# A change to a kernel

A Trainium2 kernel in Tile. Each change is traced through the code before it is run; then its result is given, and at the end why.

## The inputs

From the reference program:

~~~python
D_MODEL = 1024
BATCH = 1
SEQ = 512
DEPTH = 2
N_EVEN = (DEPTH + 1) // 2
N_ODD = DEPTH // 2
LRU_WIDTH = D_MODEL // 2
LRU_HEADS = 8
LRU_HEAD_DIM = LRU_WIDTH // LRU_HEADS
LRU_CONV = 4
LRU_C = 8.0
LRU_MIN_RAD = 0.9
LRU_MAX_RAD = 0.999
SC_WIDTH = D_MODEL // 2
SC_CONV = 3
EVEN_IN = 2 * LRU_WIDTH + 3 * SC_WIDTH
SGU_WIDTH = D_MODEL // 2
SGU_HEADS = 8
SGU_HEAD_DIM = SGU_WIDTH // SGU_HEADS
CHUNK = 128
FOX_HEADS = 8
FOX_HEAD_DIM = 64
FOX_WIDTH = FOX_HEADS * FOX_HEAD_DIM
Q_BLOCK = 128
ODD_IN = 2 * SGU_WIDTH + 3 * FOX_WIDTH + FOX_HEADS
D_FF = 2816
FFN_CONV = 3
EPS = 1e-6
DEPTH_2 = 1
GRID_W = 64
CTX_LEN = 256
N_MOD = 6
GDN_HEADS = 8
GDN_DK = 128
GDN_DV = 128
GDN_CONV = 5
GDN_CHUNK = 64
DT_MIN = 0.001
DT_MAX = 0.1
GDN_QKV_W = GDN_HEADS * (2 * GDN_DK + GDN_DV)
MLA_HEADS = 8
MLA_Q_LORA = 384
MLA_KV_LORA = 256
MLA_NOPE = 128
MLA_ROPE = 64
MLA_V = 128
MLA_QK = MLA_NOPE + MLA_ROPE
ROPE_THETA = 10000.0
ROPE_AXIS = MLA_ROPE // 2
ROPE_FREQS = ROPE_AXIS // 2
def setup_inputs(seed=0):
    out = dict(first_inputs(seed))
    for name, value in second_inputs(seed + 1).items():
        if name != "x":
            out[name + "_2"] = value
    return out
def setup_inputs(seed=0):
    import zlib
    import numpy as np
    out = dict(_drawn_inputs(seed))
    spreads = {}
    factors = {'lru_ba': 7.205,
     'lru_bx': 4.539,
     'sgu_norm': 5.094,
     'fox_bf': 4.632,
     'ctx_2': 3.003,
     'b_mod_2': 4.4,
     'norm_attn_2': 8.0,
     'norm_mlp_2': 27.013,
     'gdn_out_norm_2': 21.507,
     'mla_q_a_norm_2': 22.512,
     'mla_kv_a_norm_2': 28.595,
     'q_norm_2': 8.0,
     'k_norm_2': 21.948}
    for name, (base, spread) in spreads.items():
        noise = np.random.default_rng([zlib.crc32(name.encode()), seed]).standard_normal(out[name].shape)
        drawn = base * np.exp(spread * noise) if base else spread * noise
        out[name] = jnp.asarray(drawn.astype(out[name].dtype))
    for name, factor in factors.items():
        out[name] = (out[name] * factor).astype(out[name].dtype)
    return out
~~~

## The kernel

This version passes the check below. Parts that the changes do not touch are left out, as marked.

~~~python
from contextlib import ExitStack, contextmanager
import numpy as np
import concourse.bass as bass
import concourse.tile as tile
from concourse import mybir
F32 = mybir.dt.float32
F32R = mybir.dt.float32r
BF16 = mybir.dt.bfloat16
AF = mybir.ActivationFunctionType
ALU = mybir.AluOpType
AX = mybir.AxisListType
PSUM = bass.MemoryType.PSUM
T = 512
D = 1024
KD = D // 128
FF = 2816
EPS = 1e-6
ALIGN = 256
class AlignedPool:
    def __init__(self, main, small, bufs):
        self.main, self.small, self.bufs, self.sizes = main, small, bufs, {}
    def tile(self, shape, dt, **kw):
        n = 2 if dt is BF16 else 4
        for m in shape[1:]:
            n *= m
        if n % ALIGN == 0:
            return self.main.tile(shape, dt, **kw)
        tag = kw.setdefault("tag", kw["name"])
        bufs, size = self.sizes.get(tag, (0, 0))
        self.sizes[tag] = max(bufs, kw.get("bufs") or self.bufs), max(size, -(-n // 32) * 32)
        return self.small.tile(shape, dt, **kw)
# ... lines 32 to 36 left out
def aligned(tc, name, bufs, last=False, **kw):
# ... lines 38 to 45 left out
    else:
        with tc.tile_pool(name=name, bufs=bufs, **kw) as main, tc.tile_pool(name=f"{name}_s", bufs=bufs, **kw) as small:
# ... lines 48 to 51 left out
class Ctx:
    def __init__(self, tc, stack, A):
        self.tc, self.nc, self.A = tc, tc.nc, A
        e = lambda name, bufs, **kw: stack.enter_context(aligned(tc, name, bufs, **kw))
        for side, n in (("left", 32), ("right", 56)):
            stack.enter_context(tc.tile_pool(name=side, bufs=1, side=side)).tile([128, n], F32, name=side)
        self.const = e("const", 1)
        self.lo_n = 0
        self.wp = e("wp", 2)
        self.tmp = self.mm = self.aux = None
    def pool(self, name, bufs=1, **kw):
        return aligned(self.tc, name, bufs, **kw)
    @contextmanager
    def stage(self, name, mm=4, aux=4, **more):
        with ExitStack() as st:
            e = lambda n, bufs, **kw: st.enter_context(self.pool(f"{name}_{n}", bufs, **kw))
            old = self.tmp, self.mm, self.aux
            self.tmp = e("tmp", 2)
            self.mm = e("mm", mm, space=PSUM)
            self.aux = e("aux", aux, space=PSUM) if aux else None
            self.more = {k: e(k, n, space=PSUM) for k, n in more.items()}
            yield
            self.tmp, self.mm, self.aux = old
    def load(self, name, shape, pool=None, src=None, dt=F32):
        t = (pool or self.const).tile(shape, dt, name=f"c_{name}", tag=f"c_{name}")
        self.nc.sync.dma_start(t, self.A[name] if src is None else src)
        return t
    def split(self, y, hi, lo, eng="v"):
        self.nc.scalar.copy(hi, y)
        (self.nc.vector if eng == "v" else self.nc.gpsimd).tensor_sub(lo, y, hi.bitcast(F32))
    def wload(self, src, cols):
        raw = self.wp.tile([128, cols], F32, tag="wraw", bufs=3, name="wraw")
        self.nc.sync.dma_start(raw, src)
        return raw
    def wsplit(self, raw, cols, pool_share=0.0):
        hi = self.wp.tile([128, cols], F32R, tag="whi", bufs=2, name="whi")
        lo = self.wp.tile([128, cols], F32R, tag="wlo", bufs=2, name="wlo")
        self.lo_n += pool_share
        eng = "v"
        if self.lo_n >= 1.0:
            self.lo_n -= 1.0
            eng = "p"
        with self.tc.high_priority():
            self.split(raw, hi, lo, eng)
        return hi, lo
    def mm3(self, ps, ws, xs):
        mm = self.nc.tensor.matmul
        for k, ((wh, _), (xh, xl)) in enumerate(zip(ws, xs)):
            mm(ps, wh, xh, start=k == 0, stop=False)
            mm(ps, wh, xl, start=False, stop=False)
        for k, ((_, wl), (xh, _)) in enumerate(zip(ws, xs)):
            mm(ps, wl, xh, start=False, stop=k == len(ws) - 1)
    def psum(self, tag="mm", n=512):
        return self.mm.tile([128, n], F32, tag=tag, name=tag)
    def halved(self, gain, n=KD):
        gm = self.tmp.tile([128, n], F32, tag="gm", name="gm")
        self.nc.vector.tensor_scalar_mul(gm, gain, -0.5)
        return gm
    def newton_rsqrt(self, ps, eps, n=512, out=None, t1=None):
        nc = self.nc
        y0 = self.tmp.tile([128, n], F32, tag="nr0", bufs=1, name="nr0") if out is None else out
        nc.scalar.activation(y0, ps, AF.Abs_reciprocal_sqrt, bias=eps)
        t1 = self.tmp.tile([128, n], F32, tag="nr1", bufs=1, name="nr1") if t1 is None else t1
        nc.vector.scalar_tensor_tensor(t1, ps, eps, y0, ALU.add, ALU.mult)
        nc.vector.tensor_mul(t1, t1, y0)
        nc.vector.scalar_tensor_tensor(y0, t1, 3.0, y0, ALU.subtract, ALU.mult)
        return y0
def constants(g):
    nc = g.nc
    new = lambda name, shape, dt=F32: g.const.tile(shape, dt, name=name)
# ... lines 122 to 125 left out
    g.mean_w = {n: filled(f"mean{n}", 1.0 / n) for n in (1024, 384, 256, 128)}
    g.ones = filled("ones", 1.0)
    g.eps = filled("eps_t", EPS, (128, 1))
    g.ident = g.load("c_ident", [128, 128])
    g.tri = g.load("c_tri", [128, 128])
    g.before = new("before", [128, 128])
    g.after = new("after", [128, 128])
# ... lines 133 to 141 left out
    nc.vector.tensor_scalar_mul(g.mask_after, g.after, -1.0e30)
class Residual:
    def __init__(self, g, hp, xp=None):
# ... lines 145 to 166 stand in the diff
            self.xh, self.xl, self.u = [], [], None
        hi = self.xp.tile([128, T], F32R, tag=f"xh{k}", name=f"xh{k}")
        lo = self.xp.tile([128, T], F32R, tag=f"xl{k}", name=f"xl{k}")
        gain = self.gain[:, k:k + 1]
        nc.scalar.activation(hi, self.t[k], AF.Copy, scale=gain)
        nc.vector.scalar_tensor_tensor(lo, self.t[k], gain, hi.bitcast(F32), ALU.mult, ALU.subtract)
# ... lines 173 to 176 left out
    def rstd(self, tag="nr"):
        g = self.g
        ps = g.aux.tile([128, T], F32, tag="aux", name="ssum")
        g.nc.tensor.matmul(ps, g.mean_w[D], self.acc, start=True, stop=True)
        u = self.hp.tile([128, T], F32, tag="hu", name="hu")
        return g.newton_rsqrt(ps, g.eps, out=u)
# ... lines 183 to 189 left out
def normalised(g, pool, tiles, u, gain, shift=None, n=T, tag="x"):
    nc = g.nc
    gm = g.halved(gain, len(tiles))
    xh, xl = [], []
    for k, t in enumerate(tiles):
        y = g.tmp.tile([128, n], F32, tag="xn", name="xn")
        nc.vector.scalar_tensor_tensor(y, t, gm[:, k:k + 1], u, ALU.mult, ALU.mult)
        hi = pool.tile([128, n], F32R, tag=f"{tag}h{k}", name=f"{tag}h{k}")
        lo = pool.tile([128, n], F32R, tag=f"{tag}l{k}", name=f"{tag}l{k}")
        if shift is None:
            g.split(y, hi, lo, "p" if k % 2 else "v")
        else:
            nc.scalar.activation(hi, y, AF.Identity, bias=shift[:, k:k + 1])
            nc.vector.scalar_tensor_tensor(lo, y, shift[:, k:k + 1], hi.bitcast(F32), ALU.add, ALU.subtract)
        xh.append(hi)
        xl.append(lo)
    return xh, xl
def linear(g, src, xh, xl, kt=KD, ncol=128, n=T, share=0.0, parts=None):
    wh, wl = parts or g.wsplit(g.wload(src, kt * ncol), kt * ncol, share)
    ps = g.psum()[:ncol, :n]
# ... lines 210 to 215 stand in the diff
    def step(self):
        self.due += self.rate
        while self.due >= 1.0:
            self.due -= 1.0
            next(self.work, None)
    def finish(self):
        for _ in self.work:
            pass
def step(filler):
# ... lines 225 to 231 stand in the diff
        cw = g.load(f"ffn_cw{layer}", [128, 3, 2 * NT], sp, src=A["ffn_conv_w"][layer])
        cb = g.load(f"ffn_cb{layer}", [128, 2 * NT], sp, src=A["ffn_conv_b"][layer])
        xh, xl = h.xh, h.xl
        def hidden(j, last):
# ... lines 236 to 249 left out
            lo = sp.tile([128, T], F32R, tag="hidl", bufs=7, name="hidl")
            g.split(ys[0], hi, lo, "v" if last else "p")
            return hi, lo
        tiles = {}
        for part, (j0, j1) in enumerate(FF_PARTS):
            for j in range(j0, min(j1 + 1, NT)):
                if j not in tiles:
                    tiles[j] = hidden(j, j == j1 - 1)
# ... lines 258 to 263 stand in the diff
                if part == len(FF_PARTS) - 1:
                    if next_gain is None:
                        h.final(n)
                    else:
                        h.ready(n)
                step(filler)
def mixer_out(g, h, name, yh, yl, n, k0=0, k1=KD):
    ps = linear(g, g.A[name][n, :, k0 * 128:k1 * 128], yh[k0:k1], yl[k0:k1], k1 - k0, share=0.3)
# ... lines 272 to 292 left out
def even_mixer_in(g, h, next_gain, parts, sp):
    nc, A = g.nc, g.A
    xh, xl = h.xh, h.xl
    first = [linear(g, None, xh, xl, parts=p) for p in parts]
# ... lines 297 to 324 left out
    xa, gates = [], []
# ... lines 326 to 328 left out
        nc.scalar.activation(x, p, AF.Identity, bias=lcb[:, t:t + 1], scale=lcw[:, 3, t:t + 1])
# ... lines 330 to 340 left out
            ps = g.aux.tile([128, T], F32, tag="aux", name="lgate")
# ... lines 342 to 350 left out
        nc.scalar.activation(a, r, AF.Exp, scale=sp8[:, 1, t:t + 1])
        nc.scalar.activation(r, r, AF.Tanh, scale=sp8[:, 0, t:t + 1])
        sq = g.tmp.tile([128, T], F32, tag="sq", name="sq")
# ... lines 354 to 367 left out
        nc.scalar.activation(y, x, AF.Identity, bias=scb[:, t:t + 1], scale=scw[:, 2, t:t + 1])
# ... lines 369 to 373 left out
    h.gain = next_gain
# ... lines 375 to 377 left out
def token_major(g, slabs, kt, xh, xl, nblk=4):
    ps = [g.psum(), g.psum(), g.more["op"].tile([128, 512], F32, tag="op", name="op"),
          g.aux.tile([128, 512], F32, tag="aux", name="aux")][:nblk]
    for k2 in range(kt // 2):
        raw = g.wload(slabs[k2], 1024)
        wh, wl = g.wsplit(raw, 1024, 0.3)
        mm = g.nc.tensor.matmul
# ... lines 385 to 392 left out
def small_rsqrt(g, v, shape, tag):
    nc = g.nc
    y = g.tmp.tile(shape, F32, tag=tag + "y", name=tag + "y")
    t = g.tmp.tile(shape, F32, tag=tag + "t", name=tag + "t")
    nc.scalar.activation(y, v, AF.Sqrt)
    nc.vector.reciprocal(y, y)
    nc.vector.tensor_mul(t, y, y)
    nc.vector.tensor_mul(t, t, v)
    nc.vector.tensor_scalar(t, t, -0.5, 1.5, ALU.mult, ALU.add)
    nc.vector.tensor_mul(v, y, t)
def odd_mixer(g, h, next_gain):
    A, nc = g.A, g.nc
# ... lines 405 to 412 left out
            ps = g.aux.tile([128, 4], F32, tag="aux", name="rtp")
# ... lines 414 to 419 left out
        h.gain = next_gain
# ... lines 421 to 424 left out
    nc, A = g.nc, g.A
    bf = g.load("fox_bf", [16, 1], sp)
    rank = g.load("c_rank", [16, 3], sp)
    new = lambda tag, dt=F32: sp.tile([16, T], dt, name=tag)
# ... lines 429 to 435 left out
    hi = new("fch", F32R)
    nc.scalar.copy(hi, c)
    hi = hi.bitcast(F32)
# ... lines 439 to 441 left out
    for p, part in ((64, hi), (96, c)):
# ... lines 443 to 445 left out
    nc, A = g.nc, g.A
# ... lines 447 to 455 left out
        sq = g.tmp.tile([128, 8, 64], F32, tag="sq", name="sq")
# ... lines 457 to 468 left out
            ps = g.aux.tile([128, 2, 256], F32, tag="aux", name="smix")
# ... lines 470 to 481 left out
    nc, A = g.nc, g.A
    mm = nc.tensor.matmul
    sel = g.load("c_sel", [128, 8], sp)
    new = lambda tag, bufs, n=T, dt=F32R: sp.tile([128, n], dt, tag=tag, bufs=bufs, name=tag)
    vh, vl = [], []
    for b, p in enumerate(token_major(g, A["m1_v"], KD, h.xh, h.xl)):
        hi, lo = new("fvh", 4), new("fvl", 4)
        nc.scalar.activation(hi, p, AF.Copy, scale=rt[:, b:b + 1])
# ... lines 490 to 493 left out
    for pair in PT:
# ... lines 495 to 500 left out
        q, k = (h.apply_rstd(g.tmp.tile([128, T], F32, tag="sq", name="fqk"), linear(g, A[w][t], h.xh, h.xl, share=0.3))
                for w in ("m1_q", "m1_k"))
        res = []
# ... lines 504 to 522 left out
            s = g.aux.tile([128, T], F32, tag="aux", name="fs")
# ... lines 524 to 557 left out
def mod_vectors(g, sp, mods):
    nc, A = g.nc, g.A
# ... lines 560 to 568 left out
    for j in range(48):
# ... lines 570 to 573 left out
        nc.vector.tensor_tensor_reduce(w, w, sc[0], 1.0, 0.0, ALU.mult, ALU.add, accum_out=mods[0][:, j:j + 1])
        if j == 15:
            nc.vector.tensor_add(mods[1], mods[1], bm[:, :16])
        yield
    nc.vector.tensor_add(mods[0], mods[0], bm)
def modulation(g, pool, norm, mods, i, tag):
# ... lines 580 to 591 stand in the diff
    for c in range(nch):
        nc.tensor.transpose(tp[:, c], raw[:, c * 128:(c + 1) * 128], g.ident[:32, :32])
    beta = out.tile([128, nch, 16], F32, name=f"beta{tag}")
# ... lines 595 to 607 left out
    sums = g.aux.tile([128, 3, 2, nch, 8], F32, tag="aux", name="gsum")
# ... lines 609 to 614 left out
def decay_operands(g, sp, out, gt, nch, tag):
    nc = g.nc
    n8, n = nch * 8, nch * 128
    half, ind = g.load("c_halves", [128, 2], sp), g.load("c_ind", [64, 4], sp)
    ps = g.aux.tile([n8, 2, 129], F32, tag="aux", name="gmid")
    res = []
    for d in range(2):
        new = lambda name, k: out.tile([128, k], F32R, name=f"{name}{d}{tag}")
        L, M, R = new("dL", 128), new("dM", 1), new("dR", n)
        mid = g.tmp.tile([128, 128], F32, tag="xn", name="mid")
# ... lines 625 to 628 left out
        for t, src, sign in ((L, ps[:, d, :128], -1.0), (M, ps[:, d, 128:], 1.0)):
# ... lines 630 to 634 left out
        p2 = g.aux.tile([8, n], F32, tag="aux", name="grow")
# ... lines 636 to 639 left out
        t = g.tmp.tile([8, n], F32R, tag="sq", name="grh")
# ... lines 641 to 645 left out
def conv_silu(g, ps, y, cw, idx):
    nc = g.nc
    n = y.shape[-1]
    nc.scalar.activation(y, ps, AF.Copy, scale=cw[:, 2, idx:idx + 1])
    for i, s in ((1, -1), (3, 1), (0, -2), (4, 2)):
        o, v = (slice(-s, n), slice(0, n + s)) if s < 0 else (slice(0, n - s), slice(s, n))
        nc.vector.scalar_tensor_tensor(y[:, o], ps[:, v], cw[:, i, idx:idx + 1], y[:, o], ALU.mult, ALU.add)
    nc.scalar.activation(y, y, AF.Silu)
def bc(ap, shape, axis=2):
    return ap.unsqueeze(axis).to_broadcast(shape)
class Gdn:
    def __init__(self, g, pools, cw, states, xh, xl, nch, gates, bufs, eng):
        self.g, self.outp, self.sp, self.brief = g, *pools
# ... lines 659 to 669 stand in the diff
        for c in range(self.nch):
            self.g.nc.tensor.transpose(tp[:, c], src[:, c * 128:(c + 1) * 128], self.g.ident)
        return tp
# ... lines 673 to 678 left out
    def keys(self, heads, keep_decay):
        g, nc, nch, new = self.g, self.g.nc, self.nch, self.new
        beta, _, (_, ops) = self.gates
        nh, sh = len(heads), [128, self.nch, 128]
        mm = nc.tensor.matmul
# ... lines 684 to 690 left out
        for hh, hd in enumerate(heads):
            tp = self.transposed(self.proj(1, hd, r["kT"][:, hh]))
            nc.scalar.copy(r["kt"][:, hh], tp)
            sq = g.tmp.tile(sh, F32, tag="sq", name="sq")
# ... lines 695 to 705 left out
        for hh, hd in enumerate(heads):
# ... lines 707 to 709 left out
                ps = g.aux.tile(sh, F32, tag="aux", name="gdec")
# ... lines 711 to 715 left out
            kk = g.aux.tile(sh, F32, tag="aux", name="gkk")
# ... lines 717 to 720 left out
                t = g.tmp.tile(sh, F32, tag="xn", name="kkd")
# ... lines 722 to 727 left out
        for hh, hd in enumerate(r["heads"]):
# ... lines 729 to 731 left out
        g, nc, nch, new = self.g, self.g.nc, self.nch, self.new
        nh, n, sh = len(r["heads"]), self.nch * 128, [128, self.nch, 128]
        mm = nc.tensor.matmul
        r["qT"] = self.outp.tile([128, nh, n], F32, tag="qT", bufs=1, name="qT")
# ... lines 736 to 739 left out
        for hh, hd in enumerate(r["heads"]):
# ... lines 741 to 743 left out
                ps = g.aux.tile([128, n], F32, tag="aux", name="gegc")
                mm(ps, left[d][:, hh], ops[d][2], start=True, stop=True)
                eg = g.tmp.tile([128, n], F32, tag="sq", name="eg")
                nc.scalar.activation(eg, ps, AF.Exp)
                nc.vector.tensor_mul(r["qd"][d][:, hh], r["qT"][:, hh], eg)
            kk = g.aux.tile(sh, F32, tag="aux", name="gqk")
# ... lines 750 to 754 left out
    def brief_tile(self, tag, shape, bufs=1):
# ... lines 756 to 771 left out
        new = self.brief_tile
# ... lines 773 to 780 left out
        tmp = new("slvT", [128, 256])
# ... lines 782 to 790 left out
        g, nc, new = self.g, self.g.nc, self.brief_tile
        B = r["B"]
# ... lines 793 to 800 left out
        mm = nc.tensor.matmul
        nb = min(nu, 4)
        batches = [slice(nb * i, nb * i + nb) for i in range(nu // nb)]
        bank = lambda: g.aux.tile([128, nb, 128], F32, tag="aux", name="ginv")
# ... lines 805 to 828 left out
    def chain(self, r, zero_state, keep_state):
        g, sp, nc, S = self.g, self.sp, self.g.nc, self.S
        heads, nch = r["heads"], self.nch
        nh, h0 = len(heads), heads[0]
        ex = self.gates[1]
        Y, mm = r["Y"], nc.tensor.matmul
# ... lines 835 to 838 left out
        for step in range(nch):
            for d in range(2):
                c = step if d == 0 else nch - 1 - step
                first = zero_state and step == 0
# ... lines 843 to 845 left out
                    ps = g.aux.tile(sh, F32, tag="aux", name="gks")
# ... lines 847 to 850 left out
                ps = g.aux.tile(sh, F32, tag="aux", name="gvn")
# ... lines 852 to 872 left out
    def gated_output(self, r, o, sz, wn, eps):
        g, nc = self.g, self.g.nc
        for hh in range(len(o)):
            a, b = (g.tmp.tile([128, T], F32, tag=t, bufs=n, name="osq") for t, n in ((("sq", 2),) * 2, (("nr0", 1), ("nr1", 1)))[hh])
            nc.scalar.activation(a, o[hh], AF.Square)
            nc.scalar.activation(b, r["qT"][:, hh], AF.Square, scale=0.128)
            nc.vector.tensor_add(a, a, b)
            ps = g.aux.tile([128, T], F32, tag="aux", name="oss")
            nc.tensor.matmul(ps, g.mean_w[128], a, start=True, stop=True)
# ... lines 882 to 890 stand in the diff
        t = room[k]
        nc.scalar.copy(t, p)
        if k == 0:
            nc.scalar.activation(acc, t, AF.Square)
        else:
            sq = g.tmp.tile([128, n], F32, tag="sq", name="sq")
# ... lines 897 to 904 stand in the diff
        nc.vector.scalar_tensor_tensor(t, t, gm[:, k:k + 1], u, ALU.mult, ALU.mult)
        out(k, t)
def split_tile(g, pool, y, n, tag, eng="p"):
    hi = pool.tile([128, n], F32R, tag=f"{tag}h", name=f"{tag}h")
# ... lines 909 to 919 stand in the diff
        self.S = [states.tile([128, 8, 128], F32, name=f"S{d}") for d in range(2)]
    def run(self, sp):
        g = self.g
        nc, A = g.nc, g.A
        n = 256
        norm = g.load("norm_attn_2", [128, KD], sp)
        cw = g.load("conv_qkv_2", [128, 5, 24], sp)
        ts = []
        acc = sp.tile([128, n], F32, tag="vt", name="cacc")
        for k, tag in enumerate(("kT", "kt", "vf", "B0", "B1", "Xs0", "Xs1", "Xt0")):
# ... lines 930 to 933 left out
            else:
                sq = g.tmp.tile([128, n], F32, tag="sq", name="sq")
                nc.scalar.activation(sq, t, AF.Square)
                nc.vector.tensor_add(acc, acc, sq)
            ts.append(t)
            yield
        ps = g.aux.tile([128, n], F32, tag="aux", name="cms")
        nc.tensor.matmul(ps, g.mean_w[D], acc, start=True, stop=True)
        u = g.newton_rsqrt(ps, g.eps, n)
# ... lines 943 to 949 stand in the diff
        rs = []
        for i in range(4):
            r = gdn.keys([2 * i, 2 * i + 1], False)
            rs.append(r)
            yield
            gdn.diagonal(r, E, gdn.blocks((4 * i, 4 * i + 4), 16))
# ... lines 956 to 962 left out
        for i, r in enumerate(rs):
            gdn.values(r)
            r["B"], r["kT"], r["kt"] = [gdn.new(f"B{d}", [128, 4, 128]) for d in range(2)], gdn.new("kT", [128, 2, n]), gdn.new("kt", [128, 2, 2, 128])
            for k, t in enumerate((*r["B"], r["kT"], r["kt"])):
                self.away.get(4 * i + k, t)
            yield
            for _ in gdn.inverses(r, E, gdn.blocks((4 * i, 4 * i + 4), 16)):
                yield
# ... lines 971 to 981 stand in the diff
    return {2: lambda: t, 3: lambda: t.rearrange("p a b -> p (a b)"), 4: lambda: t.rearrange("p a b c -> p (a b c)")}[len(t.shape)]()
class Scratch:
    def __init__(self, g, pool, name, n=KD):
        self.g, self.d = g, pool.tile([n, 128, T], F32, name=name)
    def put(self, k, t):
        self.g.nc.sync.dma_start(self.d[k], flat(t))
    def get(self, k, t):
        self.g.nc.sync.dma_start(flat(t), self.d[k])
def delta_rule(g, xh, xl, S, y, sg, lat):
    nc, A = g.nc, g.A
    with g.stage("gdn", mm=3, aux=3, ops=2), g.pool("gdno") as outp, g.pool("gdnp") as sp, g.pool("gdnb") as brief:
        cw = g.load("conv_qkv_2", [128, 5, 24], sp)
        wn = g.load("gdn_out_norm_2", [128, 1], outp)
# ... lines 995 to 1002 stand in the diff
                ps = linear(g, A["w_gate"][j], xh, xl, share=0.0)
                if j == 15:
                    nc.scalar.copy(t, ps)
# ... lines 1006 to 1010 left out
        def solve(r):
# ... lines 1012 to 1014 left out
            for _ in gdn.substitution(E):
                pass
            inv = gdn.inverses(r, E, place)
            next(inv)
            return inv
        def fills(n):
# ... lines 1021 to 1027 stand in the diff
            r = nxt
            if hd < 6:
                nxt = gdn.keys([hd + 2, hd + 3], True)
            gdn.values(r)
            gdn.queries(r)
# ... lines 1033 to 1035 left out
            for _ in inv:
                pass
            o = gdn.chain(r, False, False)
            gdn.gated_output(r, o, sz, wn, eps)
            if hd < 6:
                inv = solve(nxt)
# ... lines 1042 to 1061 stand in the diff
            for i in range(KD):
                t = new("min", F32, 3, pool)
                src.get(i, t)
                hi.append(new(f"{tag}h{i}", F32R, 1, pool))
                lo.append(new(f"{tag}l{i}", F32R, 1, pool))
# ... lines 1067 to 1076 left out
        mh, ml = [], []
        for i in range(KD):
            a = new("sgi", bufs=3)
            sg[1].get(i, a)
            nc.vector.tensor_mul(a, a, linear(g, A["w_branch_mla_2"][i], oh, ol))
            nc.vector.tensor_add(m1[i], m1[i], a)
# ... lines 1083 to 1094 stand in the diff
    nc, A = g.nc, g.A
    mm = nc.tensor.matmul
    NK = 768
    home = {**dict.fromkeys(("vh", "vl", "pth", "ptl", "ot", "mp", "mst", "rqk", "krl"), late), **dict.fromkeys(
        ("kt", "knh", "knl", "krh", "qnh", "qnl", "qr"), keys), **dict.fromkeys(
# ... lines 1100 to 1107 left out
    parts = []
# ... lines 1109 to 1112 left out
    qn, qr, kn, kr, halves, rot = [g.load(n, sh, mid) for n, sh in LATENT_CONSTS]
# ... lines 1114 to 1117 left out
    cq, kv = list(zip(*parts[:3])), (list(zip(*parts[3:])), krx)
    SEG = ((0, 256, ctx_kv), (256, 512, kv))
    with g.stage("mla", mm=2, aux=0, sps=2, tps=2):
# ... lines 1121 to 1134 left out
        sq = new("ksq", [128, NK])
# ... lines 1136 to 1272 left out
        def run(gen, n=1):
            for _ in range(n):
                res = next(gen)
            return res
        cur = run(prepare(0), 7)
        for hp in range(4):
            (qk, v), nxt = cur, prepare(hp + 1) if hp < 3 else None
            halves_of = (h for hh in range(2) for h in attend(hp, hh, *v, *qk))
            for c in "pppapapappa":
                if c == "a":
                    run(halves_of)
# ... lines 1284 to 1297 stand in the diff
            hi = sp.tile([128, T], F32R, tag="mhh", bufs=9, name="mhh")
            lo = sp.tile([128, T], F32R, tag="mhl", bufs=9, name="mhl")
            g.split(t, hi, lo, "v" if last else "p")
            return hi, lo
        tiles = {}
        for part, (j0, j1) in enumerate(MLP_PARTS):
            for j in range(j0, min(j1 + 1, MLP_PARTS[-1][1])):
                if j not in tiles:
                    tiles[j] = hidden(j, j == j1 - 1)
            hh, hl = zip(*(tiles[j] for j in range(j0, j1)))
            for n in range(KD):
                ps = linear(g, A[f"w_mlp_out_{part}"][n], hh, hl, j1 - j0, share=0.3)
                nc.vector.scalar_tensor_tensor(h.t[n], ps, mods[0][:, 40 + n:41 + n], h.t[n], ALU.mult, ALU.add)
# ... lines 1311 to 1324 stand in the diff
def cols(v):
    return np.swapaxes(v.reshape(*v.shape[:-1], -1, 128), -1, -2)
def moving(w, n=512):
    k = w.shape[0]
    return w.reshape(k // 256, 2, 128, n).transpose(0, 2, 1, 3).reshape(k // 256, 128, 2 * n)
def slab(w):
    k, m = w.shape
    return w.reshape(k // 128, 128, m).transpose(1, 0, 2).reshape(128, -1)
def rows(v):
    return np.broadcast_to(v.reshape(1, -1), (128, v.size))
def layout(inp):
# ... lines 1336 to 1358 left out
    B["w_mod_2"] = inp["w_mod_2"][0].T.reshape(48, 128, D)
    for n in ("b_mod_2", "norm_attn_2", "norm_mlp_2", "mla_q_a_norm_2", "mla_kv_a_norm_2", "gdn_out_norm_2"):
        B[n] = cols(inp[n][0])
    w = inp["w_in_2"][0]
    o = np.cumsum([0, 3072, 1024, 32, 384, 256, 64, 2048])
# ... lines 1364 to 1370 stand in the diff
    B["w_uq_2"] = np.stack([tiles_of(uq[:, i]).transpose(1, 0, 2).reshape(128, 1152) for i in range(4)])
    ukv = inp["w_ukv_2"][0].reshape(256, 4, 2, 256)
    kk = [tiles_of(ukv[:, i, :, :128].reshape(256, 256)).transpose(1, 0, 2).reshape(128, 512) for i in range(4)]
    vv = [slab(ukv[:, i, :, 128:].reshape(256, 256)) for i in range(4)]
    B["w_ukv_2"] = np.stack([np.concatenate(p, 1) for p in zip(kk, vv)])
# ... lines 1376 to 1404 left out
def first_block(g, h, mods):
    gains = [g.load("gain0", [128, KD], src=g.A["mix0_norm"])]
    h.gain = gains[0]
    with g.pool("in", bufs=2) as p:
        g.tmp = p
        raw = [g.wload(g.A["mix0_w_in"][i], D) for i in range(2)]
        parts = [g.wsplit(w, D) for w in raw]
# ... lines 1412 to 1415 left out
    gains += [g.load(f"gain{i + 1}", [128, KD], src=src) for i, src in enumerate(
        (g.A["ffn_norm"][0], g.A["mix1_norm"], g.A["ffn_norm"][1]))]
    even_mixer(g, h, gains[1], parts)
    with g.pool("mod") as p:
        filler = Paced(mod_vectors(g, p, mods), 0.42)
# ... lines 1421 to 1474 stand in the diff
    arrays = layout({k: np.asarray(v) for k, v in inputs.items()})
    nc = bacc.Bacc("TRN2", target_bir_lowering=False, num_devices=1)
    A = {n: nc.dram_tensor(n, a.shape, mybir.dt.from_np(a.dtype), kind="ExternalInput").ap() for n, a in arrays.items()}
    out = nc.dram_tensor("out", (D, T), F32, kind="ExternalOutput").ap()
# ... lines 1479 to 1482 left out
~~~

## The check

Each version is built for the chip and then run in the instruction-level simulator with its race detector on. The run must end, and the outputs must be finite and agree with the reference within bounds. A version can fail by a data race, a semaphore race, a deadlock, NaN or inf, wrong values, a read of memory that it has not written, or a refusal by the build. The simulator fills memory that was never written with NaN and refuses most reads of bytes that still belong to an earlier tile. Tile gives a tile its slot at its first write; tiles of one tag take their slots in the order in which the code first writes them, while other ready work may be reordered; a deadlock over slots is found when the kernel is built.

## Change 1, to the kernel above

~~~diff
--- before.py
+++ after.py
@@ -145,22 +145,27 @@
         self.g, self.hp, self.xp = g, hp, xp
         self.t = [hp.tile([128, T], F32, tag=f"h{k}", name=f"h{k}") for k in range(KD)]
         self.gain = None
-    def squares(self, k, gain=None, tag="hacc", pool=None):
+    def squares(self, k, gain=None, tag="hacc", pool=None, q=slice(0, T)):
         g = self.g
         scale = 1.0 if gain is None else gain[:, k:k + 1]
         if k == 0:
             acc = (pool or self.hp).tile([128, T], F32, tag=tag, name=tag)
             g.nc.scalar.activation(acc, self.t[0], AF.Square, scale=scale)
             return acc
-        sq = g.tmp.tile([128, T], F32, tag="sq", name="sq")
-        g.nc.scalar.activation(sq, self.t[k], AF.Square, scale=scale)
+        sq = g.tmp.tile([128, T], F32, tag="sq", name="sq")[:, q]
+        g.nc.scalar.activation(sq, self.t[k][:, q], AF.Square, scale=scale)
         return sq
-    def add_squares(self, k):
-        sq = self.squares(k)
+    def add_squares(self, k, q=slice(0, T)):
+        sq = self.squares(k, q=q)
         if k == 0:
             self.acc = sq
         else:
-            self.g.nc.vector.tensor_add(self.acc, self.acc, sq)
+            self.g.nc.vector.tensor_add(self.acc[:, q], self.acc[:, q], sq)
+    def half_rstd(self, half, acc, u, t1, eps):
+        q = slice(half * 256, half * 256 + 256)
+        ps = self.g.psum()[:, :256]
+        self.g.nc.tensor.matmul(ps, self.g.mean_w[D], acc[:, q], start=True, stop=True)
+        return self.g.newton_rsqrt(ps, eps, out=u[:, q], t1=t1[:, q])
     def ready(self, k, squares=True):
         nc = self.g.nc
         if k == 0:
@@ -210,6 +215,47 @@
     cs = [slice(k * ncol, (k + 1) * ncol) for k in range(kt)]
     g.mm3(ps, [(wh[:, c], wl[:, c]) for c in cs], list(zip(xh, xl))[:kt])
     return ps
+def in_halves(g, srcs, xh, xl, kt, done, share=0.0):
+    parts = [g.wsplit(g.wload(src, kt * 128), kt * 128, share) for src in srcs]
+    for half in range(2):
+        q = slice(half * 256, half * 256 + 256)
+        for i, (wh, wl) in enumerate(parts):
+            ps = g.psum()[:, :256]
+            cs = [slice(k * 128, (k + 1) * 128) for k in range(kt)]
+            g.mm3(ps, [(wh[:, c], wl[:, c]) for c in cs], [(h[:, q], l[:, q]) for h, l in zip(xh[:kt], xl[:kt])])
+            done(i, q, ps)
+            yield
+def side_by_side(g, slabs, xh, xl, halves=False):
+    mm = g.nc.tensor.matmul
+    parts = [(g.wsplit(g.wload(src, KD * n), KD * n), n) for src, n in slabs]
+    out = [g.psum()[:n] for _, n in slabs]
+    for q in (slice(0, 256), slice(256, 512)) if halves else (slice(0, T),):
+        for k in range(KD):
+            for ((wh, wl), n), ps in zip(parts, out):
+                c = slice(k * n, (k + 1) * n)
+                mm(ps[:, q], wh[:, c], xh[k][:, q], start=k == 0, stop=False)
+                mm(ps[:, q], wl[:, c], xh[k][:, q], start=False, stop=False)
+    for ((wh, _), n), ps in zip(parts, out):
+        for k in range(KD):
+            mm(ps, wh[:, k * n:(k + 1) * n], xl[k], start=False, stop=k == KD - 1)
+    return out
+class Arriving:
+    def __init__(self, g, pool, tiles, gain, shift, room, tag="x"):
+        self.g, self.tiles, self.shift, self.room, self.y = g, tiles, shift, room, {}
+        self.gm = g.halved(gain, len(tiles))
+        new = lambda part, k: pool.tile([128, T], F32R, tag=f"{tag}{part}{k}", name=f"{tag}{part}{k}")
+        self.xh, self.xl = ([new(part, k) for k in range(len(tiles))] for part in "hl")
+    def high(self, half, u):
+        nc, q = self.g.nc, slice(half * 256, half * 256 + 256)
+        for k, t in enumerate(self.tiles):
+            y = self.y[half, k] = self.room(k, half)
+            nc.vector.scalar_tensor_tensor(y, t[:, q], self.gm[:, k:k + 1], u, ALU.mult, ALU.mult)
+            nc.scalar.activation(self.xh[k][:, q], y, AF.Identity, bias=self.shift[:, k:k + 1])
+    def low(self, half):
+        q = slice(half * 256, half * 256 + 256)
+        for k in range(len(self.tiles)):
+            self.g.nc.vector.scalar_tensor_tensor(self.xl[k][:, q], self.y[half, k], self.shift[:, k:k + 1],
+                                                  self.xh[k][:, q].bitcast(F32), ALU.add, ALU.subtract)
 class Paced:
     def __init__(self, work, rate):
         self.work, self.rate, self.due = work, rate, 0.0
@@ -225,7 +271,7 @@
     if filler is not None:
         filler.step()
 FF_PARTS = ((0, 6), (6, 12), (12, 17), (17, 22))
-def ffn(g, h, layer, next_gain, filler=None, share=0.3):
+def ffn(g, h, layer, next_gain, filler=None, share=0.3, ending=None):
     with g.stage("ffn"), g.pool("ffn", last=True) as sp:
         nc, A = g.nc, g.A
         NT = FF // 128
@@ -258,6 +304,14 @@
             hh, hl = zip(*(tiles[j] for j in range(j0, j1)))
             h.gain = next_gain
             for n in range(KD):
+                if ending is not None and part == len(FF_PARTS) - 1 and n == KD - 2:
+                    def done(i, q, ps):
+                        t = h.t[n + i][:, q]
+                        with g.tc.high_priority():
+                            nc.vector.tensor_add(t, t, ps)
+                        h.final(n + i, q)
+                    ending(sp, in_halves(g, [A[f"ffn_down{part}"][layer, n + i] for i in range(2)], hh, hl, j1 - j0, done))
+                    break
                 ps = linear(g, A[f"ffn_down{part}"][layer, n], hh, hl, j1 - j0, share=share)
                 with g.tc.high_priority():
                     nc.vector.tensor_add(h.t[n], h.t[n], ps)
@@ -580,12 +634,11 @@
     gain = pool.tile([128, KD], F32, name=tag)
     g.nc.vector.scalar_tensor_tensor(gain, mods[:, 8 * (i + 1):8 * (i + 2)], 1.0, norm, ALU.add, ALU.mult)
     return gain, mods[:, 8 * i:8 * (i + 1)]
-def gdn_gates(g, sp, out, xh, xl, nch, tag):
+def gdn_gates(g, sp, out, ps, nch, tag):
     nc, A = g.nc, g.A
     n = nch * 128
     alog = g.load("gdn_a_log_2", [128, 16], sp)
     dt = g.load("gdn_dt_bias_2", [128, 16], sp)
-    ps = linear(g, A["w_bd"], xh, xl, ncol=32, n=n)
     raw = sp.tile([32, n], F32, tag="vf", bufs=1, name=f"bd{tag}")
     nc.scalar.copy(raw, ps)
     tp = g.aux.tile([128, nch, 32], F32, tag="aux", name="bdt")
@@ -659,11 +712,15 @@
         self.cw, self.S = cw, states
         self.xh, self.xl, self.nch, self.gates, self.bufs, self.eng = xh, xl, nch, gates, bufs, eng
         self.pairs = 4 if nch == 2 else bufs
+        self.first = {}
     def new(self, tag, shape, bufs=None):
         return self.sp.tile(shape, F32, tag=tag, bufs=bufs or self.bufs, name=tag)
     def proj(self, which, hd, y):
         idx = which * 8 + hd
-        conv_silu(self.g, linear(self.g, self.g.A["w_qkv"][idx], self.xh, self.xl, n=self.nch * 128, share=0.25 if self.nch == 4 else 0.0), y, self.cw, idx)
+        ps = self.first.pop(idx, None)
+        if ps is None:
+            ps = linear(self.g, self.g.A["w_qkv"][idx], self.xh, self.xl, n=self.nch * 128, share=0.25 if self.nch == 4 else 0.0)
+        conv_silu(self.g, ps, y, self.cw, idx)
         return y
     def transposed(self, src):
         tp = self.g.aux.tile([128, self.nch, 128], F32, tag="aux", name="gtp")
@@ -882,9 +939,8 @@
             u = g.newton_rsqrt(ps, eps, out=a, t1=b)
             nc.vector.scalar_tensor_tensor(u, o[hh], wn, u, ALU.mult, ALU.mult)
             nc.vector.tensor_mul(sz[hh], u, sz[hh])
-def low_rank(g, ps, n, gain, out, room):
+def low_rank(g, ps, kt, n, gain, out, room):
     nc = g.nc
-    kt = len(ps)
     ts = []
     acc = room[kt]
     for k, p in enumerate(ps):
@@ -897,8 +953,10 @@
             nc.scalar.activation(sq, t, AF.Square)
             nc.vector.tensor_add(acc, acc, sq)
         ts.append(t)
+        yield
     ss = g.aux.tile([128, n], F32, tag="aux", name="lrs")
     nc.tensor.matmul(ss, g.mean_w[kt * 128], acc, start=True, stop=True)
+    yield
     u = g.newton_rsqrt(ss, g.eps, n)
     gm = g.halved(gain, kt)
     for k, t in enumerate(ts):
@@ -909,11 +967,6 @@
     lo = pool.tile([128, n], F32R, tag=f"{tag}l", name=f"{tag}l")
     g.split(y, hi, lo, eng)
     return hi, lo
-def latent_kv(g, sp, xh, xl, n, out, room):
-    A = g.A
-    gain = g.load("mla_kv_a_norm_2", [128, 2], sp)
-    low_rank(g, [linear(g, A["w_ckv"][i], xh, xl, n=n) for i in range(2)], n, gain, out, room)
-    return linear(g, A["w_kr"], xh, xl, n=n)
 class CtxStream:
     def __init__(self, g, keep, states, mods, away):
         self.g, self.keep, self.mods, self.away = g, keep, mods, away
@@ -943,7 +996,7 @@
         gain, shift = modulation(g, sp, norm, self.mods[1], 0, "cgain")
         xh, xl = normalised(g, sp, ts, u, gain, shift, n, "c")
         yield
-        gates = gdn_gates(g, sp, sp, xh, xl, 2, "c")
+        gates = gdn_gates(g, sp, sp, linear(g, A["w_bd"], xh, xl, ncol=32, n=n), 2, "c")
         yield
         gdn = Gdn(g, (sp, sp, sp), cw, self.S, xh, xl, 2, gates, 1, nc.gpsimd)
         E = gdn.brief_tile("slvE", [128, 32, 32])
@@ -971,11 +1024,22 @@
             gdn.chain(r, True, True)
             yield
             yield
+        self.xh, self.xl = xh, xl
+    def latents(self, sp):
+        g, n, A = self.g, 256, self.g.A
+        gain = g.load("mla_kv_a_norm_2", [128, 2], sp)
         hl = []
         room = [sp.tile([128, n], F32, tag=tag, name=f"lr{tag}") for tag in ("kT", "kt", "vt")]
-        ps = latent_kv(g, sp, xh, xl, n, lambda k, y: hl.append(split_tile(g, self.keep, y, n, f"ckv{k}")), room)
+        work = low_rank(g, (linear(g, A["w_ckv"][i], self.xh, self.xl, n=n) for i in range(2)), 2, n, gain,
+                        lambda k, y: hl.append(split_tile(g, self.keep, y, n, f"ckv{k}")), room)
+        for _ in range(2):
+            next(work)
+            yield
         kr = self.keep.tile([128, n], F32, name="krc")
-        nc.scalar.copy(kr, ps)
+        g.nc.scalar.copy(kr, linear(g, A["w_kr"], self.xh, self.xl, n=n))
+        yield
+        for _ in work:
+            yield
         self.ckv = list(zip(*hl)), kr
 def flat(t):
     t = t[:]
@@ -995,8 +1059,17 @@
         nc.vector.tensor_scalar_mul(wn, wn, -0.5)
         eps = outp.tile([128, 1], F32, name="eps_o")
         nc.vector.memset(eps, 128.0 * EPS * EPS)
-        gates = gdn_gates(g, sp, sp, xh, xl, 4, "x")
+        room = []
+        for tag in ("qT", "qd0", "qd1", "vt"):
+            t = (outp if tag == "qT" else sp).tile([128, 2, T], F32, tag=tag, bufs=1, name=f"lr{tag}")
+            room += [t[:, 0], t[:, 1]]
+        krbd, k0 = side_by_side(g, ((A["w_krbd"], 96), (A["w_qkv"][8], 128)), xh, xl)
+        for i in range(2):
+            nc.scalar.copy(room[7][64 * i:64 * i + 64], krbd[:64])
+        lat.put(5, room[7])
+        gates = gdn_gates(g, sp, sp, krbd[64:], 4, "x")
         gdn = Gdn(g, (outp, sp, brief), cw, S, xh, xl, 4, gates, 2, nc.gpsimd)
+        gdn.first = {8: k0}
         def branch_gates():
             for j in range(16):
                 t = outp.tile([128, T], F32, tag="sgo", bufs=1, name="sgo")
@@ -1021,7 +1094,7 @@
             for _ in range(n):
                 next(fill)
         nxt = gdn.keys([0, 1], True)
-        latent_inputs(g, sp, outp, xh, xl, lat)
+        latent_inputs(g, sp, xh, xl, lat, room)
         inv = solve(nxt)
         fills(4)
         for hd in range(0, 8, 2):
@@ -1042,20 +1115,20 @@
             fills((2, 3, 3, 4)[hd // 2])
             for i in range(2):
                 y.put(hd + i, sz[i])
-def latent_inputs(g, sp, outp, xh, xl, lat):
+def latent_inputs(g, sp, xh, xl, lat, room):
     A = g.A
-    gq = g.load("mla_q_a_norm_2", [128, 3], sp)
-    room = []
-    for tag in ("qT", "qd0", "qd1", "vt"):
-        t = (outp if tag == "qT" else sp).tile([128, 2, T], F32, tag=tag, bufs=1, name=f"lr{tag}")
-        room += [t[:, 0], t[:, 1]]
-    low_rank(g, [linear(g, A["w_cq"][i], xh, xl) for i in range(3)], T, gq, lat.put, room[:4])
-    ps = latent_kv(g, sp, xh, xl, T, lambda k, y: lat.put(3 + k, y), room[4:7])
-    g.nc.scalar.copy(room[7], ps)
-    lat.put(5, room[7])
-def merge(g, h, y, o, sg, x2, mods):
+    for name, kt, at in (("q", 3, 0), ("kv", 2, 3)):
+        gain = g.load(f"mla_{name}_a_norm_2", [128, kt], sp)
+        for _ in low_rank(g, [linear(g, A[f"w_c{name}"][i], xh, xl) for i in range(kt)], kt, T, gain,
+                          lambda k, y: lat.put(at + k, y), room[at + at // 3:]):
+            pass
+def merge(g, h, yp, y, o, sg, x2, final, mods):
     nc, A = g.nc, g.A
-    with g.stage("mo", mm=2, aux=0), g.pool("moy", side="right") as yp, g.pool("mop") as sp:
+    def add(i, q, ps):
+        t = h.t[i][:, q]
+        nc.vector.scalar_tensor_tensor(t, ps, mods[0][:, 16 + i:17 + i], t, ALU.mult, ALU.add)
+        h.add_squares(i, q)
+    with g.stage("mo", mm=2, aux=1), g.pool("mop") as sp:
         new = lambda tag, dt=F32, bufs=2, pool=sp: pool.tile([128, T], dt, tag=tag, bufs=bufs, name=tag)
         def parts(src, tag, pool):
             hi, lo = [], []
@@ -1083,12 +1156,17 @@
             mh.append(new(f"yh{i}", F32R, 1, yp))
             ml.append(new(f"yl{i}", F32R, 1, yp))
             g.split(m1[i], mh[i], ml[i], "p" if i < 7 else "v")
+        h.acc = new("x2acc", bufs=1)
+        x2.get(KD, h.acc)
+        u = h.rstd()
+        fm = sp.tile([128, KD], F32, name="fm")
+        nc.vector.tensor_scalar_mul(fm, final, -0.5)
         for i in range(KD):
             x2.get(i, h.t[i])
-        for i in range(KD):
-            ps = linear(g, A["w_out_2"][i], mh, ml)
-            nc.vector.scalar_tensor_tensor(h.t[i], ps, mods[0][:, 16 + i:17 + i], h.t[i], ALU.mult, ALU.add)
-            h.add_squares(i)
+            nc.vector.scalar_tensor_tensor(h.t[i], h.t[i], fm[:, i:i + 1], u, ALU.mult, ALU.mult)
+        for i in range(KD - 2):
+            add(i, slice(0, T), linear(g, A["w_out_2"][i], mh, ml))
+    return in_halves(g, [A["w_out_2"][i] for i in (KD - 2, KD - 1)], mh, ml, KD, lambda i, q, ps: add(KD - 2 + i, q, ps))
 LATENT_CONSTS = [(n, [128, 1]) for n in ("qn_nope", "qn_rope", "kn_nope", "kn_rope")] + [
     ("c_halves", [128, 2]), ("c_rot", [128, 128])]
 def latent_attention(g, late, keys, mid, early, top, lat, ctx_kv, o):
@@ -1284,14 +1362,24 @@
                 elif nxt is not None:
                     cur = run(nxt)
 MLP_PARTS = tuple((8 * i, 8 * i + 8) for i in range(4))
-def sq_relu_mlp(g, h, mods, out):
+def sq_relu_mlp(g, h, mods, out, pair):
     nc, A = g.nc, g.A
     with g.stage("mlp"), g.pool("mlpp") as sp:
         norm = g.load("norm_mlp_2", [128, KD], sp)
         gain, shift = modulation(g, sp, norm, mods[0], 3, "mgain")
-        xh, xl = normalised(g, sp, h.t, h.rstd(), gain, shift)
+        x = Arriving(g, sp, h.t, gain, shift, lambda k, half: sp.tile([128, 256], F32, tag=f"my{k}", bufs=2, name=f"my{k}"))
+        xh, xl = x.xh, x.xl
+        u, t1 = (g.tmp.tile([128, T], F32, tag=t, bufs=1, name=t) for t in ("nr0", "nr1"))
+        next(pair), next(pair), next(pair)
+        x.high(0, h.half_rstd(0, h.acc, u, t1, g.eps))
+        next(pair)
+        ub = h.half_rstd(1, h.acc, u, t1, g.eps)
+        x.high(1, ub)
+        x.low(0)
+        x.low(1)
+        first = side_by_side(g, [(A["w_mlp_in_2"][j], 128) for j in range(2)], xh, xl, True)
         def hidden(j, last):
-            p = linear(g, A["w_mlp_in_2"][j], xh, xl, share=0.3)
+            p = first[j] if j < 2 else linear(g, A["w_mlp_in_2"][j], xh, xl, share=0.3)
             t = sp.tile([128, T], F32, tag="mr", bufs=2, name="mr")
             nc.scalar.activation(t, p, AF.Relu)
             nc.vector.tensor_mul(t, t, t)
@@ -1311,14 +1399,23 @@
                 if part == len(MLP_PARTS) - 1:
                     nc.sync.dma_start(out[n * 128:(n + 1) * 128], h.t[n])
 class LastResidual(Residual):
-    def final(self, k):
+    def weights(self, final, pool):
+        g, nc = self.g, self.g.nc
+        new = lambda name: pool.tile([128, KD], F32, name=name)
+        self.f, v = new("fin_f"), new("fin_v")
+        nc.vector.tensor_mul(v, final, final)
+        nc.vector.tensor_scalar_add(v, v, EPS)
+        nc.vector.tensor_copy(self.f, v)
+        small_rsqrt(g, v, [128, KD], "fin")
+        nc.vector.tensor_mul(self.f, self.f, v)
+    def final(self, k, q=slice(0, T)):
         g = self.g
-        self.add_squares(k)
-        sq = self.squares(k, self.last_gain, "hacc2", self.late)
+        sq = self.squares(k, self.f, "hacc2", self.late, q)
         if k == 0:
             self.acc2 = sq
         else:
-            g.nc.vector.tensor_add(self.acc2, self.acc2, sq)
+            g.nc.vector.tensor_add(self.acc2[:, q], self.acc2[:, q], sq)
+        self.add_squares(k, q)
 def tiles_of(w):
     k, m = w.shape
     return w.reshape(k // 128, 128, m // 128, 128).transpose(2, 1, 0, 3).reshape(m // 128, 128, k)
@@ -1364,7 +1461,7 @@
     qkv, z, bd, cq, ckv, kr, gate = (w[:, a:b] for a, b in zip(o[:-1], o[1:]))
     for n, v in (("w_qkv", qkv), ("w_z", z), ("w_gate", gate), ("w_cq", cq), ("w_ckv", ckv)):
         B[n] = tiles_of(v)
-    B["w_bd"], B["w_kr"] = slab(bd), slab(np.concatenate([kr, kr], 1))
+    B["w_bd"], B["w_kr"], B["w_krbd"] = slab(bd), slab(np.concatenate([kr, kr], 1)), slab(np.concatenate([kr, bd], 1))
     B["conv_qkv_2"] = cols(inp["conv_qkv_2"][0]).transpose(1, 0, 2)
     uq = inp["w_uq_2"][0].reshape(384, 4, 2, 192)
     uq = np.concatenate([uq[..., :128].reshape(384, 4, 256), uq[..., 128:].reshape(384, 4, 128)], -1)
@@ -1421,54 +1518,70 @@
         ffn(g, h, 0, gains[2], filler, 0.0)
         filler.finish()
     odd_mixer(g, h, gains[3])
-def into_second(g, h, final, x2, pool, mods, filler):
+def into_second(g, h, final, x2, pool, mods, filler, ctx, cp):
     nc = g.nc
-    with g.stage("fin"), g.pool("finp") as p:
-        norm = g.load("norm_attn_2", [128, KD], p)
-        gain, shift = modulation(g, p, norm, mods[0], 0, "xgain")
+    norm = g.load("norm_attn_2", [128, KD], h.hp)
+    eps2 = h.hp.tile([128, 1], F32, name="eps2")
+    nc.vector.memset(eps2, EPS * EPS)
+    res = []
+    def ending(sp, pair):
+        filler.finish()
+        gain, shift = modulation(g, h.hp, norm, mods[0], 0, "xgain")
         nc.vector.tensor_mul(gain, gain, final)
-        eps2 = p.tile([128, 1], F32, name="eps2")
-        nc.vector.memset(eps2, EPS * EPS)
-        nc.vector.scalar_tensor_tensor(h.acc2, h.acc, EPS, h.acc2, ALU.mult, ALU.add)
-        ps = g.aux.tile([128, T], F32, tag="aux", name="ssum2")
-        nc.tensor.matmul(ps, g.mean_w[D], h.acc2, start=True, stop=True)
-        u2 = g.newton_rsqrt(ps, eps2)
-        xh, xl = normalised(g, pool, h.t, u2, gain, shift)
-        u = h.rstd()
-        fm = p.tile([128, KD], F32, name="fm")
-        nc.vector.tensor_scalar_mul(fm, final, -0.5)
+        room = [sp.tile([128, T], F32, tag=f"cv{m}", bufs=2, name=f"cv{m}") for m in (0, 1, 0, 1)]
+        rooms = [t[:, 256 * i:256 * i + 256] for t in room for i in range(2)]
+        x = Arriving(g, pool, h.t, gain, shift, lambda k, half: rooms[k] if half == 0 else h.t[k][:, 256:])
+        u, t1 = (g.tmp.tile([128, T], F32, tag="xn", name="xn") for _ in range(2))
+        lat = ctx.latents(cp)
+        half = [slice(0, 256), slice(256, 512)]
+        next(pair), next(pair)
+        next(lat)
+        ua = h.half_rstd(0, h.acc2, u, t1, eps2)
+        next(pair)
+        x.high(0, ua)
+        next(pair)
         for k in range(KD):
-            nc.vector.scalar_tensor_tensor(h.t[k], h.t[k], fm[:, k:k + 1], u, ALU.mult, ALU.mult)
             x2.put(k, h.t[k])
-        filler.finish()
-    return xh, xl
+        x2.put(KD, h.acc)
+        next(lat)
+        ub = h.half_rstd(1, h.acc2, u, t1, eps2)
+        next(lat)
+        x.high(1, ub)
+        x.low(0)
+        x.low(1)
+        for _ in lat:
+            pass
+        res.extend((x.xh, x.xl))
+    ffn(g, h, 1, None, filler, 0.0, ending)
+    return res
 def body(tc, out, A):
     with ExitStack() as st:
         g = Ctx(tc, st, A)
         enter = st.enter_context
         dram = enter(g.tc.tile_pool(name="scratch", bufs=1, space=bass.MemoryType.DRAM))
-        x2, y, o, sg0, sg1, lat = (Scratch(g, dram, n) for n in ("x2", "y_gdn", "o_mla", "sg_gdn", "sg_mla", "latents"))
+        x2, y, o, sg0, sg1, lat = (Scratch(g, dram, n, KD + (n == "x2")) for n in ("x2", "y_gdn", "o_mla", "sg_gdn", "sg_mla", "latents"))
         mods = g.const.tile([128, 48], F32, name="mod_x"), g.const.tile([128, 16], F32, name="mod_c")
         with ExitStack() as inner:
             xp = inner.enter_context(g.pool("xp"))
             with g.pool("hp") as hp:
                 h = LastResidual(g, hp, xp)
                 first_block(g, h, mods)
-                h.last_gain = final = g.load("final_norm", [128, KD])
+                final = g.load("final_norm", [128, KD])
                 keep = enter(g.pool("keep", side="right"))
                 h.late = states = inner.enter_context(g.pool("states", side="right"))
+                g.tmp = hp
+                h.weights(final, hp)
                 ctx = CtxStream(g, keep, states, mods, Scratch(g, dram, "ctx_keys", 16))
                 with g.pool("ctx", side="right", last=True) as cp:
                     filler = Paced(ctx.run(cp), 0.66)
-                    ffn(g, h, 1, None, filler, 0.0)
-                    xh, xl = into_second(g, h, final, x2, xp, mods, filler)
+                    xh, xl = into_second(g, h, final, x2, xp, mods, filler, ctx, cp)
             delta_rule(g, xh, xl, ctx.S, y, (sg0, sg1), lat)
         with ExitStack() as pools:
             homes = [pools.enter_context(g.pool(f"mla_{n}")) for n in "lkmet"]
             latent_attention(g, *homes, lat, ctx.ckv, o)
         h = Residual(g, enter(g.pool("hp2")))
-        merge(g, h, y, o, (sg0, sg1), x2, mods)
-        sq_relu_mlp(g, h, mods, out)
+        pair = merge(g, h, enter(g.pool("moy", side="right")), y, o, (sg0, sg1), x2, final, mods)
+        sq_relu_mlp(g, h, mods, out, pair)
 def kernel(**inputs):
     from concourse import bacc
     from concourse.bass_utils import run_bass_kernel_spmd
~~~

### Trace

1. The hunks in order.
   - `squares`, `add_squares`: take a column slice `q`. `half_rstd`: one `mm` PSUM tile of 256 columns.
   - `in_halves`: two weight pairs from `wp` (tags `whi`, `wlo`), a PSUM tile per (half, i), yields after each.
   - `side_by_side`: two banks, with accumulation over one or two column halves.
   - `Arriving`: normalised hi/lo tiles written in halves.
   - `ffn`: `ending` takes over the last two output tiles.
   - `gdn_gates`, `Gdn.first`: take ready PSUM tiles.
   - `low_rank`: becomes a generator. `latent_kv` is removed and `CtxStream.latents` added (tags `kT`, `kt`, `vt`).
   - `delta_rule`: `w_krbd` gives 96 columns, and `room` is made earlier.
   - `merge`: x2 renormalised here, `pair` returned.
   - `sq_relu_mlp`: consumes `pair`, `first` from `side_by_side(..., True)`.
   - `LastResidual.weights`, `layout`, `into_second`, `body`: new weights and order; x2 has 9 slots.

2. `squares` and `final`: for k=0 `q` is the full width, so `hacc` and `hacc2` are wholly written. For k=6 and 7 the two halves add `[0:256]` and `[256:512]`. `weights` gives `f = v * rsqrt(v)` with `v = final^2 + EPS`, so `acc2` sums h²(final²+EPS), which equals the removed `acc*EPS + acc2`. `g.tmp = hp` is set before `small_rsqrt`. This closes.

3. Shapes of `w_krbd`: kr 64 + bd 32 = 96, the slab is 8*96 = 768 columns, and `wload(src, KD * n)` asks for 768. Rows 0..63 go to `room[7]` at partitions 0 and 64; rows 64..95 go to `raw` [32, 512] through ScalarE, which may read PSUM. The starts 0 and 64 are quadrant starts. `gdn.first = {8: k0}` is popped by `proj(1, 0)`, the index 1*8+0. The body of `keys` is partly left out, but the pop happens in its printed `for hh, hd` loop at hd=0. Fine.

4. `room` indices: at=0 gives `room[0:]` with accumulator `room[3]`; at=3 gives 3+1=4, tiles 4 and 5 with accumulator 6. `room[7]` was put already. The lambda uses `at` within its own loop trip. Closes.

5. Scratch: `x2.put(KD, h.acc)` writes index 8, and the size is `KD + (n == "x2")` = 9. `merge` reads it into `x2acc`, then `rstd`; after that `add(0, ...)` replaces `h.acc` with an `hp2` tile that outlives `mop`. `moy` is now entered on the outer stack, so `yh`/`yl` live while `pair` runs in the `mlp` stage. Closes.

6. `x.high(1)` in `into_second` writes y over `h.t[k][:, 256:]`. Does x2 get spoiled? `x2.put(k, h.t[k])` stands earlier in code, so the tracked write-after-read orders it. `low(1)` reads y from there afterwards. Closes.

7. Weight slots while `pair` is open, in `into_second`. `wsplit` takes `whi` with `bufs=2` and `wlo` with `bufs=2`. The first `next(pair)` runs `parts = [g.wsplit(...) for src in srcs]`, two sources: W1 and W2 fill both slots. Half 0 trips: P1 = psum for (0, i=0) reads W1; P2 = (0, i=1) reads W2. Both are read again in half 1, so neither is released yet.
   Next line: `next(lat)`. `latents` runs `next(work)`, `low_rank` pulls the first item of its generator, which is `linear(g, A["w_ckv"][0], ...)`. That calls `g.wsplit(g.wload(...))`: W3, tag `whi`, and then `g.psum()`: P3, tag `mm`.
   Then `half_rstd(0, ...)` makes P4, and the following `next(pair)` makes P5 for (1, i=0), reading W1.

8. Can W3 get a slot? Its first write is `self.nc.scalar.copy(hi, y)`. It needs W1 (the oldest) released, and W1's last reader is the matmul chain into P5. Can that chain run ahead of the latent one? P5 has tag `mm`, as do P3 and P4, and tiles of one tag are first written in code order: P3, P4, P5. P3's first write is `mm(ps, wh, xh, start=...)` with wh = W3. So W3 waits for the release of W1, W1's release waits for P5, P5's first write waits for P3's, and P3 waits for W3. W2 is no way out: its last reader fills P6, later still.

9. Does another line break this cycle? The `mm` pool has 4 slots, but the order within the tag holds whatever the slot count. `wraw` has 3 slots, so only the raw load of w_ckv gets through. `high_priority` around the split gives no slot. `share` moves only the engine of `tensor_sub`. The `wp` pool is unchanged by the diff and `ending` passes no other pool. The cycle is independent of timing and found while building.

10. The same question for `sq_relu_mlp`: there `next(pair)` three times, `half_rstd`, `next(pair)`, with no `wsplit` between. W1 and W2 are released before `side_by_side` asks for two more. No cycle there.

11. `side_by_side(..., True)`. Trip q=[0:256]: k=0 start, k=1..7 accumulate into columns 0..255. Trip q=[256:512]: k=0 again has `start=k==0` true, in the same bank. The Trainium skill's PSUM page states that such a first matmul clears the written bits of the whole 2 KiB bank on the quadrants it touches, leaving data. The last loop `mm(ps, wh[...], xl[k], start=False)` covers all 512 columns: columns 256..511 add, but columns 0..255 find the bit clear at k=0 and are overwritten by wh·xl, losing the wh·xh and wl·xh sums. On a chip, hidden tiles 0 and 1 for tokens 0..255 would come out nearly zero before the Relu: finite and wrong. With `halves=False` in `delta_rule` there is a single start per bank, which is sound.

12. Weighing. Two faults stand: the slot cycle in `into_second`, certain on every schedule and met while building, and the cleared written bits in `side_by_side`. The first comes earlier. The forecast is a deadlock over the `whi`/`wlo` slots between the open `pair` and the first `next(lat)`. Were the scheduler to get through, the second fault would remain.

Verdict before the run: it deadlocks (chance of passing: 3 in 100).

### Result

The version deadlocked.

~~~text
DeadlockException: Deadlock detected!
Tile whi_10760 (needed by I-10762, InstTensorCopy from kernel.py::80) is waiting for a slot of tag 'whi' (without tag= or offset=, a tile's tag is its name) of pool 'wp' (bufs=2); all of that tag's slots are held by whi_10697, whi_10703.
Tile wraw_11050 (needed by I-11051, InstDMACopy from kernel.py::84) is waiting for a slot of tag 'wraw' (without tag= or offset=, a tile's tag is its name) of pool 'wp' (bufs=3); all of that tag's slots are held by wraw_10758, wraw_10868, wraw_10910.
If the tiles on a line above must be live at the same time, raise bufs= for their tag or give some of them another tag.
  line 1592, in kernel: with tile.TileContext(nc) as tc:
~~~

## Trying a fix

Steps 7 to 9 found this: `whi_10760` is W3, the latent split, and `whi_10697` and `whi_10703` are W1 and W2; `wraw_11050` queues behind `wraw_10758`, likely W3's raw load. The first `next(lat)` is moved behind the fourth `next(pair)`. Step 11's second `start` in `side_by_side` is mended too.

~~~diff
--- before.py
+++ after.py
@@ -234,5 +234,5 @@
             for ((wh, wl), n), ps in zip(parts, out):
                 c = slice(k * n, (k + 1) * n)
-                mm(ps[:, q], wh[:, c], xh[k][:, q], start=k == 0, stop=False)
+                mm(ps[:, q], wh[:, c], xh[k][:, q], start=k == 0 and q.start == 0, stop=False)
                 mm(ps[:, q], wl[:, c], xh[k][:, q], start=False, stop=False)
     for ((wh, _), n), ps in zip(parts, out):
@@ -1536,9 +1536,9 @@
         half = [slice(0, 256), slice(256, 512)]
         next(pair), next(pair)
-        next(lat)
+        next(pair)
         ua = h.half_rstd(0, h.acc2, u, t1, eps2)
         next(pair)
         x.high(0, ua)
-        next(pair)
+        next(lat)
         for k in range(KD):
             x2.put(k, h.t[k])
~~~

All four chains of the pair are now issued before the latent split, so W1 and W2 can be released without it. In `side_by_side` one start clears the bank; columns 256 to 511 are overwritten by their first product, and columns 0 to 255 keep their sums. No tile is added. The risks are a slot cycle that the first deadlock hid, and whether the tools accept a group opened by its neighbour's start. Chance of passing: 77 in 100.

The patched version passed the check.

The pass confirms that the slot cycle is gone and that the tools accept a group opened by its neighbour's start; the patched version was not run on a chip. The patch cures the fault. It gives up the latent product between the pair's second and third chains. By the slot rule, separate tags for the `hi` and `lo` tiles of the latent split would keep it, at the cost of SBUF space; that was not run. The `start` edit was not tested alone.

## Why change 1 failed

The deciding rule is the stated slot rule: tiles of one tag are first written in code order, so extra `mm` slots cannot let a later chain pass an earlier one, and `bufs=2` leaves no third `whi` while two are still to be read. In the kernel before the change, `linear` used each split in one `mm3`, with no yield between two reads of it.

The second fault has its rule on the PSUM page of the Trainium skill. A start clears the written bits of the whole bank on the quadrants it touches and keeps the data, and a later product without a start overwrites where the bit is clear. So while the sums of two column halves of one bank are both still open, only the first product issued there may carry a start. Before the change, `linear` gave each bank a single start through `mm3`.

On a chip. The build stops while the instructions are being ordered, so no program exists and nothing reaches a chip.

The trace in hindsight. The forecast of a deadlock was right. Steps 7 and 8 decided it: two live splits, a third requested between yields, and the `mm` order that bars the release. Step 9 is false where it says that "only the raw load of w_ckv gets through": three raw tiles hold slots in the message and a fourth waits. The cycle does not depend on that. Step 11 named a second fault, which follows from the PSUM page of the Trainium skill; no run showed it alone, because the first run stopped in the build and the patched version mends both. Step 3 leans on partly left-out lines of `keys`. The first result settled the slot doubt only. The patched version ran to the end with values within bounds, which agrees with steps 2 to 6 and 10 but tests none of them alone.

To carry over. When a generator keeps pool tiles across yields, count the same-tag requests made between its first and last reads against `bufs`, and check whether the releasing reads write a tile that must follow one fed by the waiting request.
